# A change to a kernel

A Trainium2 kernel in raw Bass for eight cores. Each change is traced through the code before it is run; then its result is given, and at the end why.

## The inputs

From the reference program:

~~~python
D_MODEL = 1024
BATCH = 8
SEQ = 2048
DEPTH = 1
ATTN_WIDTH = 512
HEAD_DIM = 64
N_DIFF_HEADS = ATTN_WIDTH // (2 * HEAD_DIM)
CONV_WIDTH = 512
CONV_KERNEL = 31
N_BUCKETS = 32
MAX_DISTANCE = 128
Q_BLOCK = 128
LN_EPS = 1e-5
DEEPNORM_ALPHA = (2.0 * DEPTH) ** 0.25
DEEPNORM_BETA = (8.0 * DEPTH) ** -0.25
D_IN = 4 * ATTN_WIDTH + 3 * CONV_WIDTH + 2 * D_MODEL
SPLITS = (ATTN_WIDTH, 2 * ATTN_WIDTH, 3 * ATTN_WIDTH, 4 * ATTN_WIDTH,
          4 * ATTN_WIDTH + 2 * CONV_WIDTH, 4 * ATTN_WIDTH + 3 * CONV_WIDTH)
kernel_name = "hybrid_diffattn_conformer_gated_deepnorm"
def setup_inputs(seed: int = 0) -> dict:
    key = jax.random.key(seed)
    ks = jax.random.split(key, 16)
    f32 = jnp.float32
    x = jax.random.normal(ks[0], (BATCH, SEQ, D_MODEL), f32)
    w_in = jax.random.normal(ks[1], (DEPTH, D_MODEL, D_IN), f32) * D_MODEL ** -0.5
    col_scale = jnp.ones((D_IN,), f32).at[2 * ATTN_WIDTH:3 * ATTN_WIDTH].set(DEEPNORM_BETA)
    w_in = w_in * col_scale
    lambda_qk = jax.random.normal(ks[2], (DEPTH, 4, HEAD_DIM), f32) * 0.1
    subln_w = 1.0 + 0.02 * jax.random.normal(ks[3], (DEPTH, 2 * HEAD_DIM), f32)
    w_attn_proj = jax.random.normal(ks[4], (DEPTH, ATTN_WIDTH, D_MODEL), f32) * ATTN_WIDTH ** -0.5 * DEEPNORM_BETA
    conv_w = jax.random.normal(ks[5], (DEPTH, CONV_KERNEL, CONV_WIDTH), f32) * CONV_KERNEL ** -0.5
    conv_b = 0.02 * jax.random.normal(ks[6], (DEPTH, CONV_WIDTH), f32)
    conv_ln_g = 1.0 + 0.02 * jax.random.normal(ks[7], (DEPTH, CONV_WIDTH), f32)
    conv_ln_b = 0.02 * jax.random.normal(ks[8], (DEPTH, CONV_WIDTH), f32)
    w_conv_proj = jax.random.normal(ks[9], (DEPTH, CONV_WIDTH, D_MODEL), f32) * CONV_WIDTH ** -0.5 * DEEPNORM_BETA
    b_conv_proj = 0.02 * jax.random.normal(ks[10], (DEPTH, D_MODEL), f32)
    w_out = jax.random.normal(ks[11], (DEPTH, D_MODEL, D_MODEL), f32) * D_MODEL ** -0.5 * DEEPNORM_BETA
    post_ln_g = 1.0 + 0.02 * jax.random.normal(ks[12], (DEPTH, D_MODEL), f32)
    post_ln_b = 0.02 * jax.random.normal(ks[13], (DEPTH, D_MODEL), f32)
    rel_bias = 0.5 * jax.random.normal(ks[14], (N_BUCKETS, N_DIFF_HEADS), f32)
    return {"x": x, "w_in": w_in, "lambda_qk": lambda_qk, "subln_w": subln_w,
            "w_attn_proj": w_attn_proj, "conv_w": conv_w, "conv_b": conv_b,
            "conv_ln_g": conv_ln_g, "conv_ln_b": conv_ln_b, "w_conv_proj": w_conv_proj,
            "b_conv_proj": b_conv_proj, "w_out": w_out, "post_ln_g": post_ln_g,
            "post_ln_b": post_ln_b, "rel_bias": rel_bias}
~~~

## The kernel

This version passes the check below. Parts that the changes do not touch are left out, as marked.

~~~python
import math
from contextlib import ExitStack
import numpy as np
import concourse.bass as bass
import concourse.mybir as mybir
from concourse.ap import AP
from concourse.bass_utils import run_bass_kernel_spmd
F32 = mybir.dt.float32
BF16 = mybir.dt.bfloat16
AF = mybir.ActivationFunctionType
ALU = mybir.AluOpType
N_CORES = 8
# ... lines 13 to 21 left out
class _Op:
    __slots__ = ("eng", "fn", "deps", "dma", "signal", "sem_key", "sig_val", "prev_ring")
# ... lines 24 to 26 left out
        self.dma = dma
# ... lines 28 to 42 left out
    def add(self, eng, fn, reads=(), writes=(), banks=(), dma=False, after=()):
        op = _Op(eng, fn, dma)
        deps = []
        for k in after:
            lw = self.last_write.get(k)
            if lw is not None:
                deps.append(lw)
            deps.extend(self.readers.get(k, ()))
        for r in reads:
            lw = self.last_write.get(r)
            if lw is not None:
                deps.append(lw)
        for w in writes:
            lw = self.last_write.get(w)
            if lw is not None:
                deps.append(lw)
            deps.extend(self.readers.get(w, ()))
        for b in banks:
            lt = self.bank_last.get(b)
            if lt is not None and lt.eng != eng:
                deps.append(lt)
        if eng != "pe":
            deps.extend(self.phase_deps)
        seen = set()
        for p in deps:
            if id(p) in seen or p is op:
                continue
            seen.add(id(p))
            if (not p.dma) and p.eng == eng and eng == "pe":
                continue
            p.signal = True
            op.deps.append(p)
        for r in reads:
            self.readers.setdefault(r, []).append(op)
        for w in writes:
            self.last_write[w] = op
            self.readers[w] = []
        for b in banks:
            self.bank_last[b] = op
        self.q[eng].append(op)
        return op
# ... lines 84 to 189 left out
class Arena:
# ... lines 191 to 195 left out
    def alloc(self, name, shape, dtype):
        esz = 2 if dtype == BF16 else 4
        size = esz
        for s in shape[1:]:
            size *= s
        size = (size + 31) // 32 * 32
        assert self.p + size <= self.end, (name, self.p, size, self.end)
        self.n += 1
        t = self.nc.alloc_sbuf_tensor_at("%s_%d" % (name, self.n), list(shape), dtype, offset=self.p)
        self.p += size
        return t
    def alloc_at(self, name, shape, dtype, offset):
        self.n += 1
        return self.nc.alloc_sbuf_tensor_at("%s_%d" % (name, self.n), list(shape), dtype, offset=offset)
# ... lines 210 to 232 left out
def host_prep(inputs, T, D):
    KC = D // 128
# ... lines 235 to 265 left out
def build(T=SEQ, D=D_MODEL):
    KC = D // 128
    NTB = T // 128
    NTT = T // 512
# ... lines 270 to 272 left out
    dt_in = lambda name, shape: nc.dram_tensor(name, list(shape), F32, kind="ExternalInput").ap()
    x_d = dt_in("x", [T, D])
# ... lines 275 to 289 left out
    wout_d = dt_in("w_out", [D, D])
    plg_d = dt_in("post_ln_g", [1, D])
    plb_d = dt_in("post_ln_b", [1, D])
    relb_d = dt_in("rel_bias", [32, 4])
    oh_d = dt_in("onehot", [33, 384])
    y_d = nc.dram_tensor("y", [T, D], F32, kind="ExternalOutput").ap()
    gscr = nc.dram_tensor("gscr", [4 * 128, 384], F32)
    S = Sched(nc)
    A = Arena(nc, 16512, 229344)
# ... lines 299 to 302 left out
    def B(i):
        return ("ps", i)
    xT = A.alloc("xT", [128, KC, T], BF16)
# ... lines 306 to 324 left out
    bcp = A.alloc("bcp", [128, KC], F32)
    wh_off = A.p
    wh = [A.alloc("wh", [128, KC, 384], BF16) for _ in range(2)]
    wv_off = A.p
    wv = A.alloc("wv", [128, KC, 512], BF16)
    wab_off = A.p
    wab = [A.alloc("wab", [128, KC, 256], BF16) for _ in range(2)]
    w4_off = A.p
    w4 = A.alloc("w4", [128, 16, NQ, 32], BF16)
    late_off = A.p
    UW = 540
    NU4 = 2
    u4 = [A.alloc("u4", [128, 4, UW], BF16) for _ in range(NU4)]
    qT = [A.alloc("qT", [128, T], BF16) for _ in range(2)]
    kT = [A.alloc("kT", [128, T], BF16) for _ in range(2)]
    vaug = A.alloc("vaug", [128, NTB, 4, 130], BF16)
    ycf_off = A.p
    ycf = [A.alloc("ycf", [128, 4, 512], F32), A.alloc_at("ycf", [128, 4, 512], F32, wab_off)]
    ab_keys = [("wab", i) for i in range(2)]
    ybf = A.alloc("ybf", [128, 4, 512], BF16)
    ysq = A.alloc("ysq", [128, 4, 512], BF16)
    mean_sb = A.alloc("mean_sb", [128, 512], F32)
    var_sb = A.alloc("var_sb", [128, 512], F32)
    rstd_c = A.alloc("rstd_c", [128, 512], F32)
    NTH = 4
    th = [A.alloc("th", [128, 512], F32) for _ in range(NTH)]
# ... lines 351 to 356 stand in the diff
    od = [A.alloc("od", [128, 4, 128], F32) for _ in range(NOB)]
    ssq = [A.alloc("ssq", [128, 4], F32) for _ in range(NOB)]
    rstd = [A.alloc("rstd", [128, 4], F32) for _ in range(NOB)]
    NOAB = 2
    oab = [A.alloc("oab", [128, 4, 128], BF16) for _ in range(NOAB)]
    NSGA = 4
    sga = [A.alloc("sga", [128, 512], F32) for _ in range(NSGA)]
    end_att = A.p
    A.p = ycf_off
    lamt = A.alloc("lamt", [128, 256], F32)
    lamp = A.alloc("lamp", [128, 128], F32)
    btf = [A.alloc("btf", [128, 128], F32) for _ in range(8)]
    relb = A.alloc("relb", [33, 4], F32)
    ohs = A.alloc("ohs", [33, 384], F32)
    lhsg = [A.alloc("lhsg", [33, 128], F32) for _ in range(4)]
    grep = [A.alloc("grep", [128, 384], F32) for _ in range(2)]
    assert A.p <= ycf_off + 16384
    A.p = end_att
    table_keys = ["lamt", "lamp0", "lamp1", "relb", "relb1", "ohs"] + [("lhsg", h) for h in range(4)] + \
                 [("btf", i) for i in range(8)] + [("grep", i) for i in range(2)] + [("gfar", i) for i in range(2)]
    def load_wh(h, k=None):
        s = h % 2
        if k is None:
            S.add("pool", lambda e: e.dma_start(out=wh[s][:, :, :], in_=wh_d[h]), writes=[("wh", s)] + [("whc", s, kk) for kk in range(4)], dma=True)
        else:
            S.add("pool", lambda e: e.dma_start(out=wh[s][:, 2 * k:2 * k + 2, :], in_=wh_d[h][:, 2 * k:2 * k + 2, :]),
                  writes=[("whc", s, k)], dma=True)
    def wh_keys(h):
        return [("wh", h % 2)] + [("whc", h % 2, k) for k in range(4)]
    def load_wab(m):
        S.add("pool", lambda e: e.dma_start(out=wab[m % 2][:, :, :], in_=wab_d[m]), writes=[("wab", m % 2)], dma=True)
    def load_xT(t, k=None):
        if k is None:
            S.add("pool", lambda e: e.dma_start(out=xT[:, :, t * 512:(t + 1) * 512], in_=xt_d[t]), writes=[("xT", t)], dma=True)
        else:
            S.add("pool", lambda e: e.dma_start(out=xT[:, 2 * k:2 * k + 2, t * 512:(t + 1) * 512], in_=xt_d[t][:, 2 * k:2 * k + 2, :]),
                  writes=[("xTc", k)], dma=True)
# ... lines 394 to 399 left out
    def load_wv(k):
        S.add("pool", lambda e: e.dma_start(out=wv[:, 2 * k:2 * k + 2, :], in_=wv_d[:, 2 * k:2 * k + 2, :]), writes=[("wvc", k)], dma=True)
# ... lines 402 to 404 left out
    load_wh(0)
# ... lines 406 to 411 left out
    S.add("sp", lambda e: e.dma_start(out=relb[0:32, :], in_=relb_d[:, :]), writes=["relb"], dma=True)
    S.add("sp", lambda e: e.dma_start(out=ohs[:, :], in_=oh_d[:, :]), writes=["ohs"], dma=True)
# ... lines 414 to 416 left out
    for tt, src, key in small:
# ... lines 418 to 461 left out
    def do(f, *a):
        return lambda: f(*a)
# ... lines 464 to 488 left out
    def v_unit(n):
        bank = rot_bank()
# ... lines 491 to 535 left out
    for t in range(1, NTT):
# ... lines 537 to 541 left out
    FB = 3
    cur_step = [0]
    late = []
    def later(k, f):
        late.append((cur_step[0] + k, f))
    def run_late(upto):
        while True:
            due = [x for x in late if x[0] <= upto]
            if not due:
                return
            x = min(due, key=lambda y: y[0])
            late.remove(x)
            x[1]()
    thc = [0]
    th_busy = set()
    def next_th():
# ... lines 558 to 561 left out
        assert i not in th_busy
# ... lines 563 to 567 left out
    def ga_unit(h, t):
        s = len(sgac) % NSGA
# ... lines 570 to 572 left out
        S.add("act", lambda e: e.activation(out=th[i][:, :], in_=ps[FB][:, :], func=AF.Tanh, scale=0.5), writes=[("th", i)], banks=[B(FB)])
        def fin():
            sga_done.add((h, t))
            th_busy.discard(i)
            S.add("dve", lambda e: e.scalar_tensor_tensor(out=sga[s][:, :], in0=th[i][:, :], scalar=1.0, in1=ps[FB][:, :],
                                                          op0=ALU.add, op1=ALU.mult),
                  reads=[("th", i)], writes=[("sga", s)], banks=[B(FB)])
        later(1, fin)
    bth = {}
    def b_unit(m, t):
        i = next_th()
        bth[(m, t)] = i
        bank = rot_bank()
        mm_fm(wab[m % 2], 0, t, bank, [("wab", m % 2)])
        S.add("act", lambda e: e.activation(out=th[i][:, :], in_=ps[bank][:, :], func=AF.Tanh, scale=0.5), writes=[("th", i)], banks=[B(bank)])
    def a_unit(m, t):
        i = bth[(m, t)]
        th_busy.discard(i)
        bank = rot_bank()
# ... lines 592 to 598 stand in the diff
        sl = u4c[0] % NU4
        u4c[0] += 1
        u4slot[(t, cc)] = sl
        for gl in range(4):
            for sh in range(4):
                w = UW if sh < 3 else UW - 1
# ... lines 605 to 611 stand in the diff
    def conv_unit(t, cc):
        sl = u4slot[(t, cc)]
        def cv(e):
            ins = None
            for q in range(NQ):
                for gl in range(4):
                    ins = e.matmul(ps[FB][32 * gl:32 * gl + 32, :], w4[:, 4 * cc + gl, q, :],
                                   u4[sl][:, gl, 4 * q:4 * q + 512], start=(q == 0), stop=(q == NQ - 1))
            return ins
        S.add("pe", cv, reads=["w4", ("u4z", sl), ("u4all", sl)], banks=[B(FB)])
        yb = ycf[t % 2]
        yk = ("ycf", t % 2, cc)
        def evict():
            S.add("dve", lambda e: e.tensor_scalar(out=yb[:, cc, :], in0=ps[FB][:, :], scalar1=convb[:, cc:cc + 1], scalar2=None, op0=ALU.add),
                  reads=["convb"], writes=[yk], banks=[B(FB)], after=table_keys + ab_keys if t < 2 else [])
        def casts():
            cast_done.add((t, cc))
            S.add("pool", lambda e: e.tensor_copy(ybf[:, cc, :], yb[:, cc, :]), reads=[yk], writes=[("ybf", cc)], after=table_keys if t == 0 else [])
            S.add("act", lambda e: e.activation(out=ysq[:, cc, :], in_=yb[:, cc, :], func=AF.Square),
                  reads=[yk], writes=[("ysq", cc)], after=table_keys if t == 0 else [])
        later(1, evict)
        later(2, casts)
        nxt = conv_order.index((t, cc)) + NU4
# ... lines 635 to 638 left out
    def mean_unit(t):
        assert all((t, cc) in cast_done for cc in range(4))
# ... lines 641 to 645 left out
        S.add("pe", stats, reads=[("ybf", cc) for cc in range(4)] + ["onesdiv"], banks=[B(FB)])
        S.add("act", lambda e: e.copy(out=mean_sb[:, :], in_=ps[FB][:, :]), writes=["mean_sb"], banks=[B(FB)])
# ... lines 648 to 652 left out
    def var_unit(t):
        yb = ycf[t % 2]
# ... lines 655 to 659 left out
        S.add("pe", stats, reads=[("ysq", cc) for cc in range(4)] + ["onesdiv"], banks=[B(FB)])
        def variance():
            assert ("mean", t) in cast_done
            S.add("dve", lambda e: e.scalar_tensor_tensor(out=var_sb[:, :], in0=ps[FB][:, :], scalar=LN_EPS, in1=var_sb[:, :],
                                                          op0=ALU.add, op1=ALU.subtract),
                  reads=["var_sb"], writes=["var_sb"], banks=[B(FB)])
        def root():
            S.add("act", lambda e: e.activation(out=var_sb[:, :], in_=var_sb[:, :], func=AF.Ln), reads=["var_sb"], writes=["var_sb"])
            S.add("act", lambda e: e.activation(out=rstd_c[:, :], in_=var_sb[:, :], func=AF.Exp, scale=-0.5),
                  reads=["var_sb"], writes=["rstd_c"])
        def centre(cc):
            S.add("dve", lambda e: e.tensor_tensor(out=yb[:, cc, :], in0=yb[:, cc, :], in1=mean_sb[:, :], op=ALU.subtract),
                  reads=["mean_sb"], writes=[("ycf", t % 2, cc)])
        def scale(cc):
            S.add("pool", lambda e: e.tensor_tensor(out=yb[:, cc, :], in0=yb[:, cc, :], in1=rstd_c[:, :], op=ALU.mult),
                  reads=["rstd_c"], writes=[("ycf", t % 2, cc)])
        def act(cc):
            j = next_th()
            S.add("act", lambda e: e.activation(out=th[j][:, :], in_=yb[:, cc, :], func=AF.Tanh, scale=hg[:, cc:cc + 1], bias=hb[:, cc:cc + 1]),
                  reads=[("ycf", t % 2, cc), "clnf"], writes=[("th", j)])
            later(1, lambda: affine(cc))
            later(2, lambda: silu(cc, j))
        def affine(cc):
            S.add("dve", lambda e: e.tensor_scalar(out=yb[:, cc, :], in0=yb[:, cc, :], scalar1=qg[:, cc:cc + 1], scalar2=qb[:, cc:cc + 1],
                                                   op0=ALU.mult, op1=ALU.add), reads=["clnf"], writes=[("ycf", t % 2, cc)])
        def silu(cc, j):
            silu_done.add((t, cc))
            th_busy.discard(j)
# ... lines 688 to 694 stand in the diff
            later(1 + cc, do(centre, cc))
            later(4 + cc, do(scale, cc))
            later(5 + cc, do(act, cc))
    def gc_unit(t, cc, rot=False):
        i = next_th()
        u = ucT[:, cc, t * 512:(t + 1) * 512]
        bank = rot_bank() if rot else FB
        mm_fm(wv, cc * 128, t, bank, ["wgc"])
        S.add("act", lambda e: e.activation(out=th[i][:, :], in_=ps[bank][:, :], func=AF.Tanh, scale=0.5), writes=[("th", i)], banks=[B(bank)])
        def fin():
            assert (t, cc) in silu_done
            th_busy.discard(i)
            S.add("dve", lambda e: e.scalar_tensor_tensor(out=th[i][:, :], in0=th[i][:, :], scalar=1.0, in1=ps[bank][:, :],
                                                          op0=ALU.add, op1=ALU.mult),
                  reads=[("th", i)], writes=[("th", i)], banks=[B(bank)])
            S.add("dve", lambda e: e.tensor_tensor(out=u, in0=u, in1=th[i][:, :], op=ALU.mult),
                  reads=[("th", i)], writes=[("ucT", cc, t)])
        if rot:
# ... lines 713 to 721 stand in the diff
    def load_wgc():
# ... lines 723 to 729 stand in the diff
    LOOK = 2
    def qk_units(h):
        out = []
        for t in range(NTT):
            out.append(do(qk_unit, "kT", h, t, FB, "dve"))
            out.append(do(qk_unit, "qT", h, t, FB, "act"))
        return out
    def conv_units(t):
        return [do(conv_unit, t, cc) for cc in range(4)] + [do(mean_unit, t), do(var_unit, t)]
    def gc_units(t, rot=False):
        return [do(gc_unit, t, cc, rot) for cc in range(4)]
    def ga_units(h):
        return [do(ga_unit, h, t) for t in torder]
    def spread(a, b):
        out = []
        na, nb = len(a), len(b)
        i = j = 0
        while i < na or j < nb:
            if j >= nb or (i < na and i * nb <= j * na):
                out.append(a[i])
                i += 1
            else:
                out.append(b[j])
                j += 1
        return out
    def chain(*fs):
        return lambda: [f() for f in fs]
    def tail_of(units, f):
        return units[:-1] + [chain(units[-1], f)]
    for m in range(4):
        for t in range(NTT):
# ... lines 761 to 764 left out
            if m == 1 and t == 0:
                load_wab(2)
            if m == 2 and t == 0:
                load_wab(3)
                load_wgc()
                load_wh(1)
        if m == 0:
            late_tables()
        if m < NU4:
# ... lines 774 to 786 stand in the diff
    tcount = [0]
    info = {}
    pending = []
    deferred_tr = []
    ACCB = [0, 1, 2]
    def acc_loc(c, rr):
        a = c * 4 + rr
        return ACCB[a // 3], (a % 3) * 130, (a % 3 == 0)
    def emit_scores(i):
# ... lines 796 to 801 left out
        def sc(e):
# ... lines 803 to 807 left out
            for c in range(2):
                for dist in range(2):
                    qb_ = j + dist
                    if qb_ < 4 * t or qb_ >= 4 * t + 4:
                        continue
# ... lines 813 to 816 left out
        near = [("BT8", h, dist) for dist in range(2) if 4 * t <= j + dist < 4 * t + 4]
        S.add("pe", sc, reads=[("kT", hs, j // 4), ("qT", hs, t), "ident"] + near,
              banks=[B(sb[0]), B(sb[1])])
        pi = ptc[0] % NPT
        ptc[0] += 1
        pdv = pd[i % 2][:, :].rearrange("p (c n) -> p c n", c=2)
        S.add("act", lambda e: e.activation(out=pT2[pi][:, :, 0:ncol], in_=pdv[:, :, 0:ncol], func=AF.Exp, scale=SCALE),
              writes=[("pT", pi)], banks=[B(sb[0]), B(sb[1])])
        info[i] = (r, c0, pi)
# ... lines 826 to 840 stand in the diff
        ob = tcount[0] % NOB
        tb = tcount[0] % NOAB
        tcount[0] += 1
        osb_ = osb[ob]
        for bi, bank in enumerate(ACCB):
            na = 3 if bi < 2 else 2
            S.add("act", copy_on("act", osb_[:, 3 * bi:3 * bi + na, :], ps[bank][:, 0:na * 130].rearrange("p (a e) -> p a e", a=na)),
                  writes=[("o", ob, bi)], banks=[B(bank)], after=[("o1", ob), ("o2", ob)])
        okeys = [("o", ob, bi) for bi in range(3)]
        chunks = [None]
        def c_rs():
            S.add("dve", lambda e: e.reciprocal(out=rs[ob][:, 0:8], in_=osb_[:, :, 128]), reads=okeys, writes=[("rs", ob)])
            S.add("dve", lambda e: e.tensor_scalar(out=rs[ob][:, 4:8], in0=rs[ob][:, 4:8], scalar1=neglam[:, 0:1], scalar2=None,
                                                   op0=ALU.mult), reads=[("rs", ob), "neglam"], writes=[("rs", ob)])
        chunks.append(c_rs)
        def bc(x):
            return x.unsqueeze(2).to_broadcast([128, 4, 128])
        def c_o1():
            S.add("dve", lambda e: e.tensor_tensor(out=od[ob][:, :, :], in0=osb_[:, 0:4, 0:128], in1=bc(rs[ob][:, 0:4]), op=ALU.mult),
                  reads=[("rs", ob)] + okeys, writes=[("od", ob)])
            S.add("pool", lambda e: e.tensor_tensor(out=osb_[:, 4:8, 0:128], in0=osb_[:, 4:8, 0:128], in1=bc(rs[ob][:, 4:8]), op=ALU.mult),
                  reads=[("rs", ob)] + okeys, writes=[("o2", ob)])
        def c_o2():
            S.add("dve", lambda e: e.tensor_tensor(out=od[ob][:, :, :], in0=od[ob][:, :, :], in1=osb_[:, 4:8, 0:128], op=ALU.add),
                  reads=[("o2", ob)], writes=[("od", ob)])
            S.add("pool", lambda e: e.tensor_tensor(out=osb_[:, 0:4, 0:128], in0=od[ob][:, :, :], in1=od[ob][:, :, :], op=ALU.mult),
                  reads=[("od", ob)], writes=[("o1", ob)])
        def c_ssq():
            S.add("dve", lambda e: e.reduce_sum(out=ssq[ob][:, :], in_=osb_[:, 0:4, 0:128], axis=mybir.AxisListType.X),
                  reads=[("o1", ob)], writes=[("ssq", ob)])
            S.add("dve", lambda e: e.tensor_scalar(out=rstd[ob][:, :], in0=ssq[ob][:, :], scalar1=1.0 / 128.0, scalar2=LN_EPS,
                                                   op0=ALU.mult, op1=ALU.add),
                  reads=[("ssq", ob)], writes=[("rstd", ob)])
            S.add("pool", lambda e: e.tensor_tensor(out=rstd[ob][:, :], in0=rstd[ob][:, :], in1=mhalf[:, 0:4], op=ALU.pow),
                  reads=[("rstd", ob), "mhalf"], writes=[("rstd", ob)])
        def c_f1():
            S.add("dve", lambda e: e.tensor_tensor(out=od[ob][:, :, :], in0=od[ob][:, :, :], in1=bc(rstd[ob][:, 0:4]), op=ALU.mult),
                  reads=[("rstd", ob)], writes=[("od", ob)])
        def c_f2():
# ... lines 880 to 886 stand in the diff
                ins = None
                for rr in range(4):
                    ins = e.transpose(psb[FB][:, rr * 128:(rr + 1) * 128], oab[tb][:, rr, :], ident[:, :])
                return ins
            S.add("pe", tro, reads=[("oab", tb), "ident"], banks=[B(FB)])
            s = sgac[(h, t)]
            assert (h, t) in sga_done and all(sgac[x] != s or x == (h, t) for x in list(sgac)[list(sgac).index((h, t)):])
            S.add("dve", lambda e: e.tensor_tensor(out=oaT[:, h, t * 512:(t + 1) * 512], in0=psb[FB][:, 0:512], in1=sga[s][:, :], op=ALU.mult),
                  reads=[("sga", s)], writes=[("oaT", h, t)], banks=[B(FB)])
        pending.append(chunks)
    def drain(k):
        while k > 0 and pending:
            ch = pending[0]
            f = ch.pop(0)
            if f is not None:
                f()
            k -= 1
            if not ch:
                pending.pop(0)
# ... lines 906 to 911 left out
    for i in range(len(steps) + LOOK):
        cur_step[0] = i
        if i < len(steps):
            h = steps[i][0]
            if i % per_head == 0:
                for g in range(h):
                    while groups[g]:
                        groups[g].pop(0)()
                total = sum(cost(n) for n in range(i, i + per_head))
                n_units = len(groups[h])
# ... lines 922 to 926 left out
        due = not nxt_first and i < len(steps) and groups[h] and (n_units - len(groups[h]) + 0.5) * total < done * n_units
        gap = i - last_unit[0]
        if deferred_tr and deferred_tr[0][0] <= i and gap >= 2:
            deferred_tr.pop(0)[1]()
            last_unit[0] = i - 1
        elif due and gap >= 2 or i < len(steps) and first and groups[h] and gap >= 2:
            groups[h].pop(0)()
            last_unit[0] = i
# ... lines 935 to 964 stand in the diff
    mergedT = [A.alloc("mergedT", [128, KC, 512], BF16) for _ in range(2)]
    sg1 = [A.alloc("sg1", [128, 512], F32) for _ in range(2)]
    sg2 = [A.alloc("sg2", [128, 512], F32) for _ in range(2)]
# ... lines 968 to 985 stand in the diff
    def next_banks():
        u = unit[0]
        unit[0] += 1
        return [(u % 2) * 4 + i for i in range(4)], u % 2
    inflight = []
    def advance():
        for st in list(inflight):
# ... lines 993 to 1002 stand in the diff
                ins = e.matmul(ps[bk[0]][:, :], wg[m][:, c, 0:128], xT[:, c, tok], start=(c == 0), stop=(c == KC - 1))
            for c in range(KC):
                ins = e.matmul(ps[bk[1]][:, :], wg[m][:, c, 128:256], xT[:, c, tok], start=(c == 0), stop=(c == KC - 1))
            for c in range(4):
                ins = e.matmul(ps[bk[2]][:, :], wap[:, c, m * 128:(m + 1) * 128], oaT[:, c, tok], start=(c == 0), stop=(c == 3))
            for c in range(4):
                ins = e.matmul(ps[bk[3]][:, :], wcp[:, c, m * 128:(m + 1) * 128], ucT[:, c, tok], start=(c == 0), stop=(c == 3))
            return ins
        S.add("pe", mmC, reads=[("wg", m), "wap", "wcp"] + [("oaT", c, t) for c in range(4)] + [("ucT", c, t) for c in range(4)],
              banks=[B(b) for b in bk])
        S.add("act", lambda e: e.activation(out=sg1[sl][:, :], in_=ps[bk[0]][:, :], func=AF.Sigmoid), writes=[("sg1", sl)], banks=[B(bk[0])])
        S.add("act", lambda e: e.activation(out=sg2[sl][:, :], in_=ps[bk[1]][:, :], func=AF.Sigmoid), writes=[("sg2", sl)], banks=[B(bk[1])])
        advance()
        S.add("dve", lambda e: e.tensor_tensor(out=sg1[sl][:, :], in0=ps[bk[2]][:, :], in1=sg1[sl][:, :], op=ALU.mult),
              reads=[("sg1", sl)], writes=[("sg1", sl)], banks=[B(bk[2])])
        S.add("dve", lambda e: e.scalar_tensor_tensor(out=sg2[sl][:, :], in0=ps[bk[3]][:, :], scalar=bcp[:, m:m + 1], in1=sg2[sl][:, :],
# ... lines 1019 to 1040 stand in the diff
                  reads=[("bst0", sl)], writes=[("bst1", sl)])
            S.add("dve", lambda e: e.scalar_tensor_tensor(out=bst[sl][:, 3:4], in0=bst[sl][:, 2:3], scalar=LN_EPS, in1=bst[sl][:, 1:2],
                                                          op0=ALU.add, op1=ALU.subtract),
                  reads=[("bst2", sl), ("bst1", sl)], writes=[("bst3", sl)])
            S.add("pool", lambda e: e.tensor_tensor(out=nmr[sl][:, 0:1], in0=bst[sl][:, 3:4], in1=mhalf[:, 0:1], op=ALU.pow),
                  reads=[("bst3", sl), "mhalf"], writes=[("nmr0", sl)])
        def shift():
            S.add("dve", lambda e: e.tensor_scalar(out=nmr[sl][:, 1:2], in0=bst[sl][:, 0:1], scalar1=nmr[sl][:, 0:1], scalar2=-1.0 / D,
                                                   op0=ALU.mult, op1=ALU.mult),
                  reads=[("bst0", sl), ("nmr0", sl)], writes=[("nmr1", sl)])
        def norm():
            S.add("act", lambda e: e.activation(out=hres[sl][:, :], in_=hres[sl][:, :], func=AF.Identity, scale=nmr[sl][:, 0:1],
                                                bias=nmr[sl][:, 1:2]),
                  reads=[("nmr0", sl), ("nmr1", sl)] + hk, writes=hk)
        def gain():
            S.add("dve", lambda e: e.tensor_tensor(out=hres[sl][:, :], in0=hres[sl][:, :], in1=lng_bc[:, :], op=ALU.mult),
                  reads=hk + ["lng"], writes=hk)
            S.add("dve", lambda e: e.tensor_tensor(out=hres[sl][:, :], in0=hres[sl][:, :], in1=lnb_bc[:, :], op=ALU.add),
# ... lines 1059 to 1069 stand in the diff
                def mo(e, hf=hf, r=r, b0=b0):
                    ins = None
                    for c in range(KC):
# ... lines 1073 to 1086 stand in the diff
        advance()
    S.add("sp", lambda e: e.nop(), reads=[("y", n) for n in range(NTB)])
    S.emit()
    return nc
_CACHE = {}
def kernel(**inputs):
    x = np.asarray(inputs["x"])
    Bn, T, D = x.shape
    maps = host_prep(inputs, T, D)
    key = (T, D)
    if key not in _CACHE:
        _CACHE[key] = build(T, D)
# ... lines 1099 to 1102 left out
~~~

## The check

Each version is built for the chip and then run in the instruction-level simulator with its race detector on. The run must end, and the outputs must be finite and agree with the reference within bounds. A version can fail by a data race, a semaphore race, a deadlock, NaN or inf, wrong values, a read of memory that it has not written, or a refusal by the build. The simulator fills memory that was never written with NaN and refuses most reads of bytes that still belong to an earlier tile.

## Change 1, to the kernel above

~~~diff
--- before.py
+++ after.py
@@ -351,6 +351,7 @@
     NPT = 4
     pT2 = [A.alloc("pT", [128, 2, 512], BF16) for _ in range(NPT)]
     BT8 = A.alloc("BT8", [128, 4, 2, 128], BF16)
+    epi_off = A.p
     NOB = 2
     osb = [A.alloc("osb", [128, 8, 130], F32) for _ in range(NOB)]
     rs = [A.alloc("rs", [128, 8], F32) for _ in range(NOB)]
@@ -592,7 +593,7 @@
         mm_fm(wab[m % 2], 128, t, bank, [("wab", m % 2)])
         S.add("dve", lambda e: e.scalar_tensor_tensor(out=upad[:, m, 30 + t * 512:30 + (t + 1) * 512], in0=th[i][:, :], scalar=1.0,
                                                       in1=ps[bank][:, :], op0=ALU.add, op1=ALU.mult),
-              reads=[("th", i)], writes=[("u", m, t)], banks=[B(bank)])
+              reads=[("th", i)], writes=[("u", m, t), ("ut", m, t)], banks=[B(bank)])
     u4c = [0]
     u4slot = {}
     def load_u4(t, cc):
@@ -605,7 +606,7 @@
                 S.add("sp", lambda e, gl=gl, sh=sh, w=w: e.dma_start(
                     out=u4[sl][32 * sh:32 * sh + 32, gl, 0:w],
                     in_=upad[32 * gl:32 * gl + 32, cc, t * 512 + sh:t * 512 + sh + w]),
-                    reads=["upad0"] + [("u", cc, tt) for tt in range(max(0, t - 1), t + 1)],
+                    reads=["upad0", ("u", cc, t)] + ([("ut", cc, t - 1)] if t > 0 else []),
                     writes=[("u4", sl, gl, sh)], dma=True, after=[("u4all", sl)])
         S.add("sp", lambda e: e.nop(), reads=[("u4", sl, gl, sh) for gl in range(4) for sh in range(4)], writes=[("u4all", sl)])
     conv_order = [(t, cc) for t in range(NTT) for cc in range(4)]
@@ -688,7 +689,7 @@
             S.add("dve", lambda e: e.scalar_tensor_tensor(out=ucT[:, cc, t * 512:(t + 1) * 512], in0=th[j][:, :], scalar=1.0, in1=yb[:, cc, :],
                                                           op0=ALU.add, op1=ALU.mult),
                   reads=[("th", j), ("ycf", t % 2, cc)], writes=[("ucT", cc, t)],
-                  after=[("u", cc, tt) for tt in range(max(0, t - 1), t + 1)])
+                  after=[("u", cc, t)] + ([("ut", cc, t - 1)] if t > 0 else []))
         later(1, variance)
         later(2, root)
         for cc in range(4):
@@ -713,9 +714,9 @@
             fin()
         else:
             later(1, fin)
-    wg_off = [wh_off + k * KC * 512 for k in range(3)] + [wv_off, wv_off + KC * 512]
+    wg_off = [wh_off + k * KC * 512 for k in range(3)] + [wv_off, wv_off + KC * 512, wab_off, wab_off + KC * 512]
     wg = [A.alloc_at("wg", [128, KC, 256], BF16, off) for off in wg_off]
-    wap = A.alloc_at("wap", [128, 4, D], BF16, wab_off)
+    wap = A.alloc_at("wap", [128, 4, D], BF16, late_off)
     wcp = A.alloc_at("wcp", [128, 4, D], BF16, w4_off)
     def load_wg(m, after=()):
         S.add("pool", lambda e: e.dma_start(out=wg[m][:, :, :], in_=wg_d[m]), writes=[("wg", m)], dma=True, after=after)
@@ -723,7 +724,7 @@
         S.add("pool", lambda e: e.dma_start(out=wv[:, :, :], in_=wgc_d[:, :, :]), writes=["wgc"], dma=True, after=wv_keys)
     def load_wap():
         S.add("pool", lambda e: e.dma_start(out=wap[:, :, :], in_=wap_d), writes=["wap"], dma=True,
-              after=[("ycf", 1, cc) for cc in range(4)])
+              after=[("u4all", sl) for sl in range(NU4)] + [("u4z", sl) for sl in range(NU4)])
     def load_wcp():
         S.add("pool", lambda e: e.dma_start(out=wcp[:, :, :], in_=wcp_d), writes=["wcp"], dma=True, after=["w4"])
     torder = (3, 0, 2, 1)
@@ -774,13 +775,11 @@
             load_u4(0, m)
     wh_all = [("wh", 0), ("wh", 1)]
     groups = [
-        spread(conv_units(0), spread(ga_units(0), qk_units(1))),
-        spread(conv_units(1), spread(ga_units(1), qk_units(2))),
+        spread(conv_units(0), spread(tail_of(ga_units(0), do(load_wh, 2)), qk_units(1))),
+        spread(conv_units(1), spread(tail_of(ga_units(1), do(load_wh, 3)), qk_units(2))),
         spread(conv_units(2), spread(ga_units(2), qk_units(3))),
-        spread(tail_of(conv_units(3), chain(load_wcp)), spread(tail_of(ga_units(3), chain(*[do(load_wg, m, wh_all) for m in range(3)])), gc_units(0) + gc_units(1))),
+        spread(tail_of(conv_units(3), chain(load_wcp, load_wap)), spread(tail_of(ga_units(3), chain(*[do(load_wg, m, wh_all) for m in range(3)])), gc_units(0) + gc_units(1))),
     ]
-    groups[1][1] = chain(do(load_wh, 2), groups[1][1])
-    groups[2][1] = chain(do(load_wh, 3), groups[2][1])
     rest = gc_units(2, True) + gc_units(3, True)
     steps = [(h, t, j) for h in range(4) for t in torder for j in range(4 * t + 4)]
     ptc = [0]
@@ -826,15 +825,18 @@
     def emit_pv(i):
         h, t, j = steps[i]
         r, c0, pi = info.pop(i)
-        def pv(e):
+        def pv(e, banks=ACCB):
             ins = None
             for c in range(2):
                 for rr in range(r, 4):
                     bank, col, first = acc_loc(c, rr)
+                    if bank not in banks:
+                        continue
                     ins = e.matmul(ps[bank][:, col:col + 130], pT2[pi][:, c, rr * 128 - c0:(rr + 1) * 128 - c0],
                                    vaug[:, j, h, :], start=(j == 0 and first), stop=(j == 4 * t + rr), skip_group_check=True)
             return ins
-        S.add("pe", pv, reads=[("pT", pi), ("v", j), ("vones", j)], banks=[B(b) for b in ACCB])
+        for banks in ([[b] for b in ACCB] if j == 0 else [ACCB]):
+            S.add("pe", lambda e, banks=banks: pv(e, banks), reads=[("pT", pi), ("v", j), ("vones", j)], banks=[B(b) for b in banks])
         if j == 4 * t + 3:
             tile_epilogue(h, t)
     def tile_epilogue(h, t):
@@ -880,7 +882,7 @@
             S.add("dve", lambda e: e.tensor_tensor(out=oab[tb][:, :, :], in0=od[ob][:, :, :],
                                                    in1=subw8[:, :].unsqueeze(1).to_broadcast([128, 4, 128]), op=ALU.mult),
                   reads=[("od", ob), "subw8"], writes=[("oab", tb)])
-            deferred_tr.append((cur_step[0] + 1, c_tr))
+            deferred_tr.append((cur_step[0] + 2, c_tr))
         chunks.extend([c_o1, None, c_o2, None, c_ssq, None, c_f1, c_f2])
         def c_tr():
             def tro(e):
@@ -935,30 +937,26 @@
         run_late(i)
         if i >= LOOK:
             emit_pv(i - LOOK)
-        drain(1)
-    cur_step[0] += 1
+        drain(1 if len(pending) < 2 else 2)
     assert not any(groups[:3])
-    for f in groups[3]:
+    rest[-1] = chain(rest[-1], do(load_wg, 3, ["wgc"]), do(load_wg, 4, ["wgc"]))
+    left = [(f, 2) for f in groups[3]] + [(f, 1) for f in rest]
+    def tick(n):
+        cur_step[0] += n
+        run_late(cur_step[0])
+        drain(2)
+        if deferred_tr and deferred_tr[0][0] <= cur_step[0]:
+            deferred_tr.pop(0)[1]()
+    while left:
+        f, n = left.pop(0)
         f()
-        cur_step[0] += 3
-        run_late(cur_step[0])
-    drain(10 ** 6)
-    run_late(10 ** 6)
-    for f in rest[:2]:
-        f()
-    while deferred_tr:
-        deferred_tr.pop(0)[1]()
-    load_wap()
-    for f in rest[2:]:
-        f()
-    load_wg(3, ["wgc"])
-    load_wg(4, ["wgc"])
+        tick(n)
     S.soft_barrier()
-    A.p = late_off
+    A.p = late_off + 4 * D * 2
     if _DBG.get("stop") == "B":
         S.emit()
         return nc
-    wg.extend([A.alloc("wg", [128, KC, 256], BF16) for _ in range(5, KC)])
+    wg.extend([A.alloc("wg", [128, KC, 256], BF16) for _ in range(7, KC)])
     wout = A.alloc("wout", [128, KC, D], BF16)
     lng_bc = A.alloc("lng", [128, D], F32)
     lnb_bc = A.alloc("lnb", [128, D], F32)
@@ -968,18 +966,23 @@
     NSL = 6
     NXR = 3
     xres = [A.alloc("xres", [128, D], F32) for _ in range(NXR)]
-    hres = [A.alloc("hres", [128, D], F32) for _ in range(NSL)]
     junk = [A.alloc("junk", [128, D], BF16) for _ in range(2)]
     bst = [A.alloc("bst", [128, 4], F32) for _ in range(NSL)]
     nmr = [A.alloc("nmr", [128, 2], F32) for _ in range(NSL)]
+    assert A.p <= epi_off
+    hres = [A.alloc("hres", [128, D], F32) for _ in range(NSL)]
+    epi_keys = [(k, i) for k in ("o1", "o2", "od", "ssq", "rstd", "rs", "oab") for i in range(2)] + [("sga", i) for i in range(NSGA)] + \
+               [("o", i, b) for i in range(2) for b in range(3)]
     for m in range(5, KC):
         load_wg(m)
     for c in range(KC):
         S.add("pool", lambda e, c=c: e.dma_start(out=wout[:, c, :], in_=wout_d[c * 128:(c + 1) * 128, :]), writes=[("wout", c)], dma=True)
     for tt, src, key in ((lng_bc, plg_d.partition_broadcast(128), "lng"), (lnb_bc, plb_d.partition_broadcast(128), "lnb")):
         S.add("sp", (lambda tt=tt, src=src: lambda e: e.dma_start(out=tt[:, :], in_=src))(), writes=[key], dma=True)
-    def load_xres(n):
-        S.add("sp", lambda e: e.dma_start(out=xres[n % NXR][:, :], in_=x_d[n * 128:(n + 1) * 128, :]), writes=[("xres", n % NXR)], dma=True)
+    blocks = [4 * t + r for t in torder for r in range(4)]
+    def load_xres(k):
+        n = blocks[k]
+        S.add("sp", lambda e: e.dma_start(out=xres[k % NXR][:, :], in_=x_d[n * 128:(n + 1) * 128, :]), writes=[("xres", k % NXR)], dma=True)
     for n in range(NXR):
         load_xres(n)
     unit = [0]
@@ -993,10 +996,11 @@
             st.pop(0)()
             if not st:
                 inflight.remove(st)
-    def merge_unit(m, t):
+    def merge_unit(m, ti):
+        t = torder[ti]
         bk, sl = next_banks()
         tok = slice(t * 512, (t + 1) * 512)
-        mt = mergedT[t % 2]
+        mt = mergedT[ti % 2]
         def mmC(e):
             ins = None
             for c in range(KC):
@@ -1019,22 +1023,24 @@
                                                       op0=ALU.add, op1=ALU.mult),
               reads=[("sg2", sl), "bcp"], writes=[("sg2", sl)], banks=[B(bk[3])])
         S.add("pool", lambda e: e.tensor_tensor(out=mt[:, m, :], in0=sg1[sl][:, :], in1=sg2[sl][:, :], op=ALU.add),
-              reads=[("sg1", sl), ("sg2", sl)], writes=[("mg", m, t % 2)])
+              reads=[("sg1", sl), ("sg2", sl)], writes=[("mg", m, ti % 2)])
         advance()
-    def block_stages(n, b0):
-        sl = n % NSL
-        xs = n % NXR
+    def block_stages(k, b0):
+        n = blocks[k]
+        sl = k % NSL
+        xs = k % NXR
         hk = [("hres", sl)]
         def resid():
             S.add("dve", lambda e: e.scalar_tensor_tensor(out=hres[sl][:, :], in0=xres[xs][:, :], scalar=ALPHA, in1=pdd[b0 // 2][:, :],
                                                           op0=ALU.mult, op1=ALU.add, accum_out=bst[sl][:, 0:1]),
-                  reads=[("xres", xs)], writes=hk + [("bst0", sl)], banks=[B(b0), B(b0 + 1)])
-            if n + NXR < NTB:
-                load_xres(n + NXR)
+                  reads=[("xres", xs)], writes=hk + [("bst0", sl)], banks=[B(b0), B(b0 + 1)],
+                  after=epi_keys if k < NSL else [])
+            if k + NXR < NTB:
+                load_xres(k + NXR)
         def square():
-            S.add("act", lambda e: e.activation(out=junk[n % 2][:, :], in_=hres[sl][:, :], func=AF.Square, scale=D ** -0.5,
+            S.add("act", lambda e: e.activation(out=junk[k % 2][:, :], in_=hres[sl][:, :], func=AF.Square, scale=D ** -0.5,
                                                 accum_out=bst[sl][:, 2:3]),
-                  reads=hk, writes=[("junk", n % 2), ("bst2", sl)])
+                  reads=hk, writes=[("junk", k % 2), ("bst2", sl)])
         def rstd_():
             S.add("dve", lambda e: e.scalar_tensor_tensor(out=bst[sl][:, 1:2], in0=bst[sl][:, 0:1], scalar=1.0 / (D * D), in1=bst[sl][:, 0:1],
                                                           op0=ALU.mult, op1=ALU.mult),
@@ -1059,11 +1065,11 @@
                   reads=hk + ["lnb"], writes=hk)
             S.add("sp", lambda e: e.dma_start(out=y_d[n * 128:(n + 1) * 128, :], in_=hres[sl][:, :]), reads=hk, writes=[("y", n)], dma=True)
         return [resid, square, rstd_, shift, norm, gain]
-    def out_unit(t, pair):
+    def out_unit(ti, pair):
         bk, _ = next_banks()
-        mt = mergedT[t % 2]
+        mt = mergedT[ti % 2]
         for i in range(2):
-            n = 4 * t + 2 * pair + i
+            k = 4 * ti + 2 * pair + i
             r = 2 * pair + i
             b0 = bk[2 * i]
             for hf in range(2):
@@ -1073,14 +1079,16 @@
                         ins = e.matmul(ps[b0 + hf][:, :], mt[:, c, r * 128:(r + 1) * 128], wout[:, c, hf * 512:(hf + 1) * 512],
                                        start=(c == 0), stop=(c == KC - 1))
                     return ins
-                S.add("pe", mo, reads=[("mg", c, t % 2) for c in range(KC)] + [("wout", c) for c in range(KC)], banks=[B(b0 + hf)])
-            inflight.append(block_stages(n, b0))
+                S.add("pe", mo, reads=[("mg", c, ti % 2) for c in range(KC)] + [("wout", c) for c in range(KC)], banks=[B(b0 + hf)])
+            inflight.append(block_stages(k, b0))
             advance()
-    for t in range(NTT):
+    for ti in range(NTT):
         for m in range(KC):
-            merge_unit(m, t)
-            if t > 0 and m in (1, 3):
-                out_unit(t - 1, m // 2)
+            merge_unit(m, ti)
+            if late or pending or deferred_tr:
+                tick(2)
+            if ti > 0 and m in (1, 3):
+                out_unit(ti - 1, m // 2)
     out_unit(NTT - 1, 0)
     out_unit(NTT - 1, 1)
     while inflight:
~~~

### Trace

1. The diff in order:
 - `epi_off` marks the start of `osb` through `sga`.
 - `a_unit` adds the key `("ut", m, t)`. `load_u4` and `silu` use `ut` for the previous block.
 - `wg[5]` and `wg[6]` move to `wab_off`. `wap` moves to `late_off`, over `u4`, with new `after` keys.
 - `load_wh(2)`, `load_wh(3)` and `load_wap` move into group tails.
 - `emit_pv` splits the j==0 operation into one per accumulator bank.
 - `c_tr` is deferred by 2 steps, and `drain` runs 2 when two tiles are pending.
 - The tail becomes `left` plus `tick`, and deferred work may pass `soft_barrier`.
 - Phase D is re-laid, `hres` goes last with `epi_keys`, and tiles follow `torder`.

2. `ut`. `load_u4(t)` reads `upad` columns t*512+sh to t*512+sh+w. For sh=3 that ends at 3+539=542 past t*512, exactly the end of block t (30+512). It therefore needs block t and the last 30 columns of block t-1. `a_unit` writes both keys in one operation, so the read-after-write edges survive. At t=0 only `u` is needed, plus `upad0`.

3. Does `silu(t)` now overwrite columns still being read? The definition of `ucT` is left out. The old `after` list, naming blocks t-1 and t, fits a view of `upad` from column 0, where the write covers t*512 to (t+1)*512. `load_u4(t)` is held as a reader of `u(t)` and of `ut(t-1)`. `load_u4(t+1)` begins at (t+1)*512, so it is disjoint. `load_u4(t-1)` reads 30 columns of the range and is no longer named. However, conv(t-1) waits for its `u4all`, conv(t) follows on the PE, and `evict`, `affine` and `silu` of t follow that. The order is transitive.

4. `wap` on `u4`. `wap` takes 4*1024*2=8192 bytes. Each `u4` takes 4*540*2=4320, two take 8640, so it fits. `load_wap` is chained behind `var_unit(3)`, after conv(3,3) is emitted. Its `after` takes the last `u4all` nops and their conv readers, and `mmC` reads `"wap"`. Nothing later loads `u4`.

5. Weights.
 - `wg[5]`, `wg[6]` are 4096 bytes each, on the 8192 bytes of `wab` and `ycf[1]`. They load after the barrier. The last `ycf[1]` user is `silu(3,cc)`, which `assert (t, cc) in silu_done` puts ahead of `rest`'s end.
 - `load_wh(2)` writes slot 0 after the last `ga(0)`; the other units in that group use slot 1 (`qk_units(1)`). Head 3 mirrors this.
 - `wg[3]`, `wg[4]` follow the last `gc_unit`, with `after=["wgc"]`.

6. `emit_pv` at j==0. Here r=0, so all eight accumulators appear: a=0..2, 3..5, 6..7. Each filtered call begins with a%3==0, which carries `start`. The Trainium skill's PSUM page says `first_mm` clears the whole bank's bits; that clear still comes first in each bank. `banks` is bound as a lambda default, and `pT` gets three readers. The flags are unchanged.

7. Can a buffer be reused before its epilogue is emitted? A tile has 10 chunks. Tile 3 ends, tile 0 ends 4 steps later, tile 2 another 12, tile 1 another 8. At the worst gap tile 3 has about 6 chunks left when tile 0 arrives and clears in 3 steps at rate 2. Tile 2 reuses that `osb` 12 steps later. Safe.

8. The tail. The last iteration, E, emits the epilogue of (3,1). By then (3,2) has had 8 drains and gets its last two at E, so its `c_tr` is due at E+2. (3,1) needs 5 ticks, then 2 steps. `rest` alone gives 8 ticks; any remainder goes through `if late or pending or deferred_tr: tick(2)`. `oaT(3,1)` is first read at ti=3. `merge` on t=3 reads only `oaT(c,3)`, finished early in each head.

9. Does `silu` of t=3 precede `gc_unit(3,·,True)`? `groups[3]` has 18 units, with `var_unit(3)` third from last. With it at step s, `rest` starts no earlier than s+6. `act` 0..3 run by s+6, s+6, s+7, s+8, and their `silu` by s+8, s+8, s+9, s+10. gc(3,0) runs at s+10 and gc(3,3) at s+13. The assertions hold.

10. `th` slots are tighter. At s+7 `act` 0, 1 and 2 hold three and `gc_unit` takes the fourth. At s+8 `act(3)` may run before `silu(0)`, again four of four. A search for a free slot holds; plain rotation would meet `assert i not in th_busy`. Lines 558 to 561 of `next_th` are left out, so this stays open. The number of live slots never exceeds NTH=4.

11. Can a transpose in `tick` overwrite bank 3 while it awaits a reader? `tick` calls `run_late` before `c_tr`, and units on FB are followed by `tick(2)`, which runs every `later(1, fin)`. `c_tr` writes and reads FB in one call. In phase D, `merge_unit` emits its bank readers at once and `out_unit` calls `advance()` after each append, so `resid` is emitted before another user. `bank_last` orders the engines.

12. Space, relative to `late_off`. `epi_off`: 8640+8192+8192+16640+8192+4096+4096+6144+8192+8192+2048=82624. Phase D before `hres`: 8192+4096+16384+8192+16384+8192+12288+4096+384=78208, below 82624, so the assertion holds. `hres` ends at 102784; `sga` ends at 105472, already accepted.

13. `hres` over live epilogue buffers. Only `hres` reaches them. `resid` for k<6 has `after=epi_keys`, listing every key the chunks read or write there. The first `resid` is emitted at ti=1, m=1, after at least nine merge units with ticks, so no chunk follows it. Lower buffers meet only pre-barrier users (`late` is empty by step 9); the body of `soft_barrier` is left out.

14. Reordering. `blocks[4*ti+r]` is 4*torder[ti]+r, matching the `mergedT` columns; `xres`, `hres` and `junk` use k consistently, and `y` uses n. `mg` keys use ti%2 on both sides.

15. Weighing. No race, stale read or space fault follows from the printed lines. The riskiest new access is `hres` over the epilogue buffers, closed by `after=epi_keys if k < NSL else []` and the emission order. The remaining doubt is `next_th`, whose deciding lines are hidden. A pass is expected.

Verdict before the run: it passes the check (chance of passing: 83 in 100).

### Result

The version passed the check.

## Why change 1 passed

A near version read memory that it had not written, or went out of bounds:

~~~text
RuntimeError: Attempt to read data for sbuf tensor wg_87_129 (id: 92) accessed memory that's potentially conflicting with
  - wv_23_65 (line 204, 
~~~

From that version to this one (the hunks that bear on the fault; 8 others are left out):

~~~diff
--- before.py
+++ after.py
@@ -939,11 +940,7 @@
         drain(1 if len(pending) < 2 else 2)
     assert not any(groups[:3])
+    rest[-1] = chain(rest[-1], do(load_wg, 3, ["wgc"]), do(load_wg, 4, ["wgc"]))
     left = [(f, 2) for f in groups[3]] + [(f, 1) for f in rest]
-    while left or late or pending or deferred_tr:
-        if left:
-            f, n = left.pop(0)
-            f()
-        else:
-            n = 1
+    def tick(n):
         cur_step[0] += n
         run_late(cur_step[0])
~~~

The change deletes the straight-line `load_wg(3, ["wgc"])` and `load_wg(4, ["wgc"])`. The later loop `for m in range(5, KC)` does not cover those two, and group 3 loads only 0 to 2. What remains is `rest[-1] = chain(rest[-1], do(load_wg, 3, ["wgc"]), do(load_wg, 4, ["wgc"]))`, whose last element the `left` loop always runs before `S.soft_barrier()`.

The near version lacked that line, and no printed line of it loads these two; that no hidden line did is inferred from the message. `wg[3]` and `wg[4]` are placed at `wv_off` and `wv_off + KC * 512`, on the bytes of `wv`. `merge_unit` declares `("wg", m)`, but `add` takes a dependency only `if lw is not None`, so a key nobody wrote raises no complaint at the build. The matmul then tried to read bytes that still belonged to `wv`, which the simulator refused. The message names a `wg` tensor against `wv`; counting the printed allocations on from `wv_23` gives number 87 to `wg[3]`, the first of the two used.

The deciding rule comes from the code (a read key without a writer gives no edge) and from the message (bytes of an earlier tensor may not be read). Here the load sits behind the last `gc_unit`, the last reader of `wv`, and `after=["wgc"]` holds the DMA until that reader is done. The pass says nothing further about a chip.

The trace in hindsight. The forecast was right. Step 5 decided it: `wg[3]`, `wg[4]` "follow the last `gc_unit`, with `after=["wgc"]`", the very loads the near version lacked. Step 15 put the greatest risk on `hres` instead; the near run broke at the weights.

Recounted: 82624, 78208, 102784 and 105472 bytes, 10 chunks, 18 units, `silu` by s+10.

Step 3 rested on the unseen `ucT` definition, step 10 on the unseen body of `next_th`, step 13 on that of `soft_barrier`. The pass shows that `assert i not in th_busy` did not fire and that no race was reported for the run order.

To carry over. When a change moves loads out of straight-line code into chained units, count for each tile index of an aliased weight that exactly one load remains before its first read; a scheduler that skips read keys without a writer will not report a missing one.
